# A change to a kernel

A Trainium2 kernel in raw Bass. Each change is traced through the code before it is run; then its result is given, and at the end why.

## The inputs

From the reference program:

~~~python
D_MODEL = 2048
BATCH = 1
SEQ = 256
DEPTH = 2
MEM_LEN = 256
N_MIXERS = 2
HEAD_DIM = 128
MIX_WIDTH = D_MODEL
CROSS_HEADS = 4
CROSS_WIDTH = CROSS_HEADS * HEAD_DIM
TOK_WIDTH = MIX_WIDTH - CROSS_WIDTH
CONV_WIDTH = 3
DIFF_HEAD_DIM = 64
DIFF_HEADS = TOK_WIDTH // (2 * DIFF_HEAD_DIM)
IN_WIDTH = 3 * TOK_WIDTH + CROSS_WIDTH + MIX_WIDTH
ROPE_THETA = 10000.0
RMS_EPS = 1e-6
Q_BLOCK = 128
NEG_BIG = -1e30
N_CONV_LAYERS = (DEPTH + 1) // 2
N_DIFF_LAYERS = DEPTH // 2
kernel_name = "hybrid_shortconv_diffattn_memxattn"
_drawn_inputs = setup_inputs
def setup_inputs(seed: int = 0) -> dict:
    key = jax.random.key(seed)
    ks = jax.random.split(key, 14)
    f32 = jnp.float32
    x = jax.random.normal(ks[0], (BATCH, SEQ, D_MODEL), f32)
    mem = jax.random.normal(ks[1], (BATCH, MEM_LEN, D_MODEL), f32)
    offsets = jax.random.randint(ks[2], (BATCH, 1), 0, 1024, dtype=jnp.int32)
    positions = offsets + jnp.arange(SEQ, dtype=jnp.int32)[None, :]
    pre_norm = 1.0 + 0.05 * jax.random.normal(ks[3], (DEPTH, D_MODEL), f32)
    post_norm = 1.0 + 0.05 * jax.random.normal(ks[4], (DEPTH, D_MODEL), f32)
    mem_norm = 1.0 + 0.05 * jax.random.normal(ks[5], (DEPTH, D_MODEL), f32)
    w_in = jax.random.normal(ks[6], (DEPTH, D_MODEL, IN_WIDTH), f32) * D_MODEL ** -0.5
    w_kv_mem = jax.random.normal(ks[7], (DEPTH, D_MODEL, 2 * CROSS_WIDTH), f32) * D_MODEL ** -0.5
    w_out = jax.random.normal(ks[8], (DEPTH, MIX_WIDTH, D_MODEL), f32) * MIX_WIDTH ** -0.5
    conv_w = jax.random.normal(ks[9], (N_CONV_LAYERS, TOK_WIDTH, CONV_WIDTH), f32) * CONV_WIDTH ** -0.5
    diff_lambda = 0.1 * jax.random.normal(ks[10], (N_DIFF_LAYERS, 4, DIFF_HEAD_DIM), f32)
    diff_subln = 1.0 + 0.05 * jax.random.normal(ks[11], (N_DIFF_LAYERS, 2 * DIFF_HEAD_DIM), f32)
    return {"x": x, "mem": mem, "positions": positions, "pre_norm": pre_norm,
            "post_norm": post_norm, "mem_norm": mem_norm, "w_in": w_in,
            "w_kv_mem": w_kv_mem, "w_out": w_out, "conv_w": conv_w,
            "diff_lambda": diff_lambda, "diff_subln": diff_subln}
def setup_inputs(seed=0):
    import zlib
    import numpy as np
    out = dict(_drawn_inputs(seed))
    spreads = {}
    factors = {'mem_norm': 8.0, 'diff_lambda': 4.473, 'diff_subln': 8.0}
    for name, (base, spread) in spreads.items():
        noise = np.random.default_rng([zlib.crc32(name.encode()), seed]).standard_normal(out[name].shape)
        drawn = base * np.exp(spread * noise) if base else spread * noise
        out[name] = __import__('jax').numpy.asarray(drawn.astype(out[name].dtype))
    for name, factor in factors.items():
        out[name] = (out[name] * factor).astype(out[name].dtype)
    return out
~~~

## The kernel

This version passes the check below. Parts that the changes do not touch are left out, as marked.

~~~python
import math
import numpy as np
import concourse.bass as bass
from concourse import mybir
D_MODEL, SEQ, MEM_LEN, DEPTH = 2048, 256, 256, 2
HEAD_DIM, CROSS_HEADS, DIFF_DIM, CONV_WIDTH = 128, 4, 64, 3
CROSS_WIDTH = CROSS_HEADS * HEAD_DIM
TOK_WIDTH = D_MODEL - CROSS_WIDTH
ROPE_THETA, RMS_EPS, NEG_BIG = 10000.0, 1e-6, -1e30
P = 128
KT = D_MODEL // P
TT = SEQ // P
BCOLS = 256
ACOLS = 512
UNIT = 1024
SLOTS = 4
B_UNITS = KT * BCOLS // UNIT
A_UNITS = KT * ACOLS // UNIT
B_KT = KT // B_UNITS
K_KT = UNIT // CROSS_WIDTH
A_KT = KT // A_UNITS
PAIRS = TOK_WIDTH // BCOLS
# ... lines 23 to 29 stand in the diff
ROUND = 1.5 * 2.0 ** 23
PI_BELOW = 3.1415925
G_KM0, U_KM0 = 0, 0
G_VM0, U_VM0 = 2, 8
# ... lines 34 to 47 stand in the diff
def columns_before(G, row_groups):
    return G - row_groups
class Steps:
    def __init__(self, eng, sem, base=0):
        self.eng, self.sem, self.base, self.n = eng, sem, base, 0
    def did(self, ins):
        ins.then_inc(self.sem, 1)
        self.n += 1
    def need(self):
        if isinstance(self.base, int) and self.base + self.n == 0:
            return
        self.eng.wait_ge(self.sem, self.base + self.n)
def build(nc, x_in, mem_in, positions, pre_norm, post_norm, mem_norm, w_in, w_kv_mem, w_out,
# ... lines 61 to 63 left out
    def sb(name, shape, dt=f32):
        return nc.alloc_sbuf_tensor(name, shape, dt).ap()
    XA = sb("hT_split", [P, KT, 2 * SEQ], f32r)
    xc_at = -(-nc.sbuf_base // 32) * 32
    XC = sb("branchT_split", [P, KT, 2 * SEQ], f32r)
# ... lines 69 to 72 left out
    xres = sb("x_residual", [P, TT, D_MODEL])
    S = sb("stage_area", [P, 2 * D_MODEL])
# ... lines 75 to 77 left out
    kmT = sb("kmT", [P, CROSS_HEADS, MEM_LEN])
    vm = sb("vm", [P, MEM_LEN // P, CROSS_WIDTH])
    qmT = sb("qmT", [P, CROSS_HEADS, SEQ])
    area = sb("layer0_area", [P, D_MODEL + 4])
    small = sb("small_terms", [P, 2, 256])
    xgate = sb("cross_gate0", [P, CROSS_HEADS, SEQ])
    ident = sb("ident", [P, P])
    mask = sb("causal_mask", [P, P])
    cosT = sb("cosT", [P, SEQ])
# ... lines 87 to 93 stand in the diff
    V = S[:, 0:TT * TOK_WIDTH].rearrange("p (t d) -> p t d", t=TT)
    tanh1 = S[:, 3072:3584].rearrange("p (c t) -> p c t", c=2)
    br1 = S[:, 3584:4096].rearrange("p (c t) -> p c t", c=2)
    xprob = [a[:, 0:2048].rearrange("p (h k) -> p h k", h=2 * CROSS_HEADS) for a in (S, L1)]
    xprobT = [a[:, 2048:4096].rearrange("p (h k) -> p h k", h=CROSS_HEADS) for a in (S, L1)]
# ... lines 99 to 102 left out
    sgate = [l1(2048).rearrange("p (c t) -> p c t", c=2), l1(2560).rearrange("p (c t) -> p c t", c=2)]
    prob = L1[:, 3072:4608].rearrange("p (h m k) -> p h m k", h=2, m=2)
    probT = L1[:, 4608:5376].rearrange("p (h k) -> p h k", h=2)
    o_sb = l1(5376).rearrange("p (g e) -> p g e", g=4)
    o_sq = l1(5888).rearrange("p (g e) -> p g e", g=4)
    val1 = l1(6400).rearrange("p (c t) -> p c t", c=2)
    gpost = area[:, 0:D_MODEL]
# ... lines 110 to 117 stand in the diff
    y_junk = [xg_flat[:, 0:512], xg_flat[:, 512:1024]]
    pos_i, lam_in = S[:, 3072:3328].bitcast(i32), S[:, 3328:3584]
    turns, neg = S[:, 3584:3840], S[:, 3840:4096]
    inv_freq, rope_sign, subg = cols[:, 0:1], cols[:, 1:2], cols[:, 2:3]
# ... lines 122 to 130 left out
    ps = nc.alloc_psum_tensor("psum", [P, 8, 512], f32).ap()
    def banks(s):
        return ps[:, 2 * s:2 * s + 2, :]
# ... lines 134 to 136 left out
    def sem(name):
        return nc.alloc_semaphore(name)
    raw_loaded = [sem(f"raw_loaded{i}") for i in range(SLOTS)]
    hi_ready, lo_ready = sem("hi_ready"), sem("lo_ready")
    unit_done, half_done = sem("unit_done"), sem("half_done")
    small_copied = sem("small_copied")
    bank_free = sem("bank_free")
    mem_loaded = [sem(f"mem_loaded{i}") for i in range(STEPS)]
    x_loaded, misc_loaded = [sem(f"x_loaded{i}") for i in range(TT)], sem("misc_loaded")
    x_again = sem("x_loaded_again")
# ... lines 147 to 161 left out
    xs_ready = sem("xs_ready")
    angle_ready, table_ready = sem("angle_ready"), sem("table_ready")
    km_ready = sem("km_ready")
    xs_done, xmax_ready, xexp_done, xprob_ready = (sem("xscore_done"), sem("xmax_ready"),
# ... lines 166 to 171 stand in the diff
    out_ready = sem("out_ready")
    part_ready, root_ready = sem("y_part_ready"), sem("y_root_ready")
    dve_step = sem("dve_step")
    X_SCALE, D_SCALE = HEAD_DIM ** -0.5, DIFF_DIM ** -0.5
# ... lines 176 to 178 left out
    def _(sp):
        def unit(u, slot, dst, src):
            if not isinstance(u, int) or u >= SLOTS:
                sp.wait_ge(lo_ready, u - SLOTS + 1)
            sp.dma_start(dst, src).then_inc(raw_loaded[slot], 16)
        def column_group(u, w, col, at={}):
            w = w.rearrange("(k p) n -> p k n", p=P)
            for n in range(B_UNITS):
                if n in at:
                    at[n]()
                unit(u + n, n % SLOTS, raw[:, n % SLOTS, :].rearrange("p (k c) -> p k c", k=B_KT),
                     w[:, B_KT * n:B_KT * (n + 1), bass.ds(col, BCOLS)])
        def row_group(u, w, col, order):
            w = w.rearrange("(k p) n -> p k n", p=P)
            for n, k in enumerate(order):
                unit(u + n, n % SLOTS, raw[:, n % SLOTS, :].rearrange("p (k c) -> p k c", k=A_KT),
                     w[:, k:k + A_KT, col:col + ACOLS])
        in_order = list(range(0, KT, A_KT))
        mem_v = mem_in[0].rearrange("(t p) d -> p t d", p=P)
        x_v = x_in[0].rearrange("(t p) d -> p t d", p=P)
        def load_mem(i):
            part = slice(2 * P * i, 2 * P * (i + 1))
            sp.dma_start(mem_raw[:, :, part], mem_v[:, :, part]).then_inc(mem_loaded[i], 16)
        def load_x(t):
            sp.dma_start(xres[:, t, :], x_v[:, t, :]).then_inc(x_loaded[t], 16)
# ... lines 204 to 211 stand in the diff
                load_mem(n)
                sp.dma_start(raw[:, n, 0:CROSS_WIDTH], w[:, 2 * n, :]).then_inc(unit_begun[n], 16)
                sp.dma_start(raw[:, n, CROSS_WIDTH:], w[:, 2 * n + 1, :]).then_inc(raw_loaded[n], 16)
            for n in range(2, STEPS):
# ... lines 216 to 220 left out
        def memory(l, u):
# ... lines 222 to 224 left out
            else:
                for i in range(2):
                    column_group(u + B_UNITS * i, w_kv_mem[l], BCOLS * i)
            row_group(u + 2 * B_UNITS, w_kv_mem[l], CROSS_WIDTH, in_order)
        memory(0, U_KM0)
        for i in range(2):
# ... lines 231 to 241 stand in the diff
        for g in range(3):
            row_group(U_V + A_UNITS * g, w_in[1], 2 * TOK_WIDTH + ACOLS * g, in_order)
        def swap_halves(G, src, dst, loaded):
            sp.wait_ge(bank_free, G + 1)
            for b in range(4):
                o = 32 * (b ^ 1)
                sp.dma_start(dst[32 * b:32 * b + 32, :], src[o:o + 32, :]).then_inc(loaded, 16)
        def pair(p, first=False):
            for g, col in enumerate((0, TOK_WIDTH, GATE_COL)):
                column_group(p * (3 * B_UNITS) + (U_PAIR + B_UNITS * g), w_in[1], p * BCOLS + col)
                if g == 0 and not first:
                    swap_halves(p * 3 + (G_PAIR - 2), kT, krot, krot_loaded)
            swap_halves(p * 3 + G_PAIR, qT, qrot, qrot_loaded)
        pair(0, first=True)
        with sp.Fori(1, PAIRS) as p:
            pair(p)
        column_group(U_XG1, w_in[1], XGATE_COL)
# ... lines 259 to 265 stand in the diff
        sp.wait_ge(out_stored, 16 * len(STORES))
    @block.gpsimd
    def _(pool):
        nc.gpsimd.memset(ident, 0.0).then_inc(ident_step, 1)
# ... lines 270 to 277 left out
    def _(pe):
        mm = nc.tensor.matmul
        def first_bank_wait(G):
            if not isinstance(G, int) or G >= 2:
                pe.wait_ge(bank_free, G - 1)
        def column_group(G, u, s, X, x_steps=None, at={}):
            first_bank_wait(G)
            for n in range(B_UNITS):
                if n in at:
                    at[n]()
                if x_steps is not None:
                    pe.wait_ge(tr_lo, x_steps + 2 * (n + 1))
                pe.wait_ge(lo_ready, u + n + 1)
                hi = whi[:, n % SLOTS, :].rearrange("p (k c) -> p k c", k=B_KT)
                lo = wlo[:, n % SLOTS, :].rearrange("p (k c) -> p k c", k=B_KT)
                for k in range(B_KT):
                    kt = B_KT * n + k
                    for c in range(2):
                        o = banks(s)[:, c, :]
                        mm(o, hi[:, k, P * c:P * (c + 1)], X[:, kt, :], start=kt == 0, stop=False)
                        last = mm(o[:, SEQ:], lo[:, k, P * c:P * (c + 1)], X[:, kt, 0:SEQ],
                                  start=False, stop=kt == KT - 1)
                last.then_inc(unit_done, 1)
        def first_keys(X):
# ... lines 302 to 309 left out
            for n in range(2):
# ... lines 311 to 316 left out
                k_tile(n, 1, range(4)).then_inc(unit_done, 1)
            for n in range(2, STEPS - 1):
# ... lines 319 to 323 left out
                last.then_inc(unit_done, 1)
# ... lines 325 to 330 left out
        def row_group(G, u, s, X, order, before=None, at={}, half_first=False):
            first_bank_wait(G)
            steps = [(n, (0, 1)) for n in range(A_UNITS)]
            if half_first:
                steps = steps[:-SLOTS] + [(n, (t,)) for t in range(TT) for n in range(A_UNITS - SLOTS, A_UNITS)]
            for n, tiles in steps:
                if 0 in tiles:
                    if n in at:
                        at[n]()
                    if before:
                        before(n)
                    pe.wait_ge(lo_ready, u + n + 1)
                hi = whi[:, n % SLOTS, :].rearrange("p (k c) -> p k c", k=A_KT)
                lo = wlo[:, n % SLOTS, :].rearrange("p (k c) -> p k c", k=A_KT)
                for k in range(A_KT):
                    for t in tiles:
                        k0 = order[n]
                        xh = X[:, k0 + k, P * t:P * (t + 1)]
                        xl = X[:, k0 + k, SEQ + P * t:SEQ + P * (t + 1)]
                        o = banks(s)[:, t, :]
                        first, final = n == 0 and k == 0, n == len(order) - 1 and k == A_KT - 1
                        mm(o, xl, hi[:, k, :], start=first, stop=False)
                        mm(o, xh, lo[:, k, :], start=False, stop=False)
                        last = mm(o, xh, hi[:, k, :], start=False, stop=final)
                if 1 in tiles:
                    last.then_inc(unit_done, 1)
                elif n == A_UNITS - 1:
                    last.then_inc(half_done, 1)
# ... lines 359 to 386 left out
        def cross_values(l):
            pe.wait_ge(xpt_ready, 4 * (l + 1))
            for h in range(CROSS_HEADS):
                for m in range(MEM_LEN // P):
                    last = mm(ps[:, 4 + h // 2, 256 * (h % 2):256 * (h % 2) + 256],
                              vm[:, m, P * h:P * (h + 1)], xprobT[l][:, h, 256 * m:256 * (m + 1)],
                              start=m == 0, stop=m == 1)
            last.then_inc(xo_done, 1)
        in_order = list(range(0, KT, A_KT))
# ... lines 396 to 401 left out
        nc.tensor.transpose(ps[:, 7, 0:32], mem_rows, ident[0:32, 0:32]).then_inc(norm_turned, 1)
# ... lines 403 to 407 left out
        def turns_of(first, steps, src, ready=None):
            def run():
                if ready:
                    ready()
                for n in steps:
                    turn(first + n, src)
# ... lines 414 to 417 left out
        def rows_turn():
# ... lines 419 to 421 left out
            nc.tensor.transpose(ps[:, 7, 256:288], pre_rows, ident[0:32, 0:32]).then_inc(norm_turned, 1)
# ... lines 423 to 429 left out
        row_group(G_VM0, U_VM0, 0, XB, in_order,
                  at={6: rows_turn, 7: turns_of(N_X, range(4), xres, x_ready)})
        column_group(G_QM0, U_QM0, 1, XA, x_steps=N_X, at={1: turns_of(N_X, range(4, 8), xres)})
        column_group(G_QM0 + 1, U_QM0 + B_UNITS, 0, XA)
        column_group(G_XG0, U_XG0, 1, XA)
        pe.wait_ge(bank_free, G_QM0 + 2)
# ... lines 436 to 447 stand in the diff
            def before(n):
                if n in counts:
                    pe.wait_ge(branch_ready, counts[n])
            return before
# ... lines 452 to 459 stand in the diff
        y_wait(3)
        column_group(G_KM1 + 1, U_KM1 + B_UNITS, (G_KM1 + 1) % 2, XB)
        row_group(G_VM1, U_VM1, G_VM1 % 2, XB, in_order,
                  at={1: turns_of(N_H1, range(4), y_all, lambda: pe.wait_ge(xs_ready, 4)),
# ... lines 464 to 466 left out
        for g in range(3):
            row_group(G_V + g, U_V + A_UNITS * g, (G_V + g) % 2, XA, in_order)
            if g == 0:
                pe.wait_ge(bank_free, G_QM1 + 2)
# ... lines 471 to 496 left out
        def diff_scores(p, first=False):
# ... lines 498 to 500 left out
            for h in range(2):
                for t in range(TT):
                    for m in range(2):
                        o, rows = (score0 if t == 0 else score1)[:, m, h, :], slice(DIFF_DIM * m, DIFF_DIM * (m + 1))
# ... lines 505 to 515 left out
        pair(1, (G_PAIR + 1) % 2, second=True)
        with pe.Fori(2, PAIRS, 2) as p:
            pair(p, G_PAIR % 2)
            pair(p + 1, (G_PAIR + 1) % 2)
# ... lines 520 to 530 stand in the diff
                      half_first=g == 3)
    @block.scalar
    def _(act):
        run = nc.scalar.activation
# ... lines 535 to 538 left out
        def high(u, n, n0=0):
            for i in range(n0, n):
                slot = i % SLOTS
                act.wait_ge(raw_loaded[slot], (u + (i - slot)) * (16 // SLOTS) + 16)
                if not isinstance(u, int) or u + i >= SLOTS:
                    act.wait_ge(unit_done, u + (i - SLOTS + 1))
                run(whi[:, slot, :], raw[:, slot, :], ACT.Copy).then_inc(hi_ready, 1)
        def take_small(G, u, s):
            act.wait_ge(unit_done, u + B_UNITS)
            if not isinstance(G, int) or G >= 1:
                act.wait_ge(bank_free, G)
            run(small, banks(s)[:, :, SEQ:], ACT.Copy).then_inc(small_copied, 1)
        def ahead(u, n, at):
            for i in range(n):
                if i in at:
                    at[i]()
                high(u + SLOTS, i + 1, i)
        def column_group(G, u, s, at={}):
            ahead(u, B_UNITS, at)
            take_small(G, u, s)
        def row_group(G, u, s, outs, scale=None, at={}):
            ahead(u, A_UNITS, at)
            act.wait_ge(unit_done, u + A_UNITS)
            act.wait_ge(bank_free, G)
            if scale is None:
                run(outs, banks(s), ACT.Copy).then_inc(bank_free, 1)
            else:
                run(outs[:, 0, :], banks(s)[:, 0, :], ACT.Copy, scale=scale[:, 0:1])
                run(outs[:, 1, :], banks(s)[:, 1, :], ACT.Copy, scale=scale[:, 1:2]).then_inc(bank_free, 1)
        def out_group(i, u, s, at={}):
            ahead(u, min(A_UNITS, UNITS - (u + SLOTS)), at)
            for t in range(TT):
                if i == 2 * 4 - 1 and t == 0:
                    act.wait_ge(half_done, 1)
                else:
                    act.wait_ge(unit_done, u + A_UNITS)
                if t == 1 and i < 7:
                    act.wait_ge(y_taken, i + 1)
                if i > 0:
                    act.wait_ge(y_squared, 2 * i + t - 1)
                c = 4 * t + i % 4
                run(y_junk[t], banks(s)[:, t, :], ACT.Square, accum_out=y_ss[:, c:c + 1])\
                    .then_inc(y_squared, 1)
                if i == 7:
                    act.wait_ge(part_ready, 1)
                    act.wait_ge(y_squared, 2 * i + t + 1)
                    run(y_root[:, t:t + 1], y_ss[:, c:c + 1], ACT.Sqrt, bias=y_part[:, t:t + 1], scale=1.0 / D_MODEL)\
                        .then_inc(root_ready, 1)
# ... lines 587 to 589 left out
        def squares(src, junk, dst, done):
            run(junk, src, ACT.Square, accum_out=dst).then_inc(done, 1)
        def turned(n, X, g0):
            act.wait_ge(tr_done, n + 1)
            for k in range(2):
                kt = 2 * (n % STEPS) + k
                last = run(X[:, kt, 0:256], ps[:, 4 + n % 4, 256 * k:256 * (k + 1)], ACT.Copy,
                           scale=gT[:, g0 + kt:g0 + kt + 1])
# ... lines 598 to 608 left out
        def cross_exp(l):
            act.wait_ge(xmax_ready, l + 1)
            for g in range(2 * CROSS_HEADS):
                run(xprob[l][:, g, :], ps[:, 4 + g // 2, 256 * (g % 2):256 * (g % 2) + 256], ACT.Exp,
                    bias=xnegmax[:, g:g + 1], scale=X_SCALE, accum_out=xsum[:, g:g + 1]).then_inc(xexp_done, 1)
        def cross_take(l):
            for h in range(CROSS_HEADS):
                act.wait_ge(xt_done, 4 * l + h + 1)
                run(xprobT[l][:, h, :], ps[:, 4 + h, :], ACT.Copy).then_inc(xpt_ready, 1)
        def steps_of(first, steps, X, g0):
            return lambda: [turned(first + n, X, g0) for n in steps]
        def half_squares(src, half, t, column, done):
            part = slice(half * (D_MODEL // 2), (half + 1) * (D_MODEL // 2))
            at = 4 * half + column
            run(sq_junk[:, t, :], src[:, t, part], ACT.Square, accum_out=half_ss[:, at:at + 1]).then_inc(done, 1)
# ... lines 624 to 630 left out
        def first_high(n, half):
            act.wait_ge(raw_loaded[n] if half else unit_begun[n], 16)
            part = slice(CROSS_WIDTH * half, CROSS_WIDTH * (half + 1))
            run(whi[:, n, part], raw[:, n, part], ACT.Copy).then_inc(hi_ready if half else hi_begun, 1)
# ... lines 635 to 653 left out
        def take_keys(i):
            act.wait_ge(*((unit_done, STEPS) if i else (keys_half, 1)))
            if i:
                act.wait_ge(bank_free, 1)
            run(small, banks(i)[:, :, SEQ:], ACT.Copy).then_inc(small_copied, 1)
# ... lines 659 to 664 left out
        high(STEPS, 3, 2)
        x_squares(1, 0)
        high(STEPS, 4, 3)
        x_squares(1, 1)
# ... lines 669 to 675 stand in the diff
        def tanh_of(G, src, dst):
            act.wait_ge(bank_free, G + 1)
            run(dst, src, ACT.Tanh, scale=0.5).then_inc(tanh_done, 1)
        column_group(G_XG0, U_XG0, 1)
        tanh_of(G_XG0, val0, xin)
        cross_exp(0)
# ... lines 682 to 696 stand in the diff
            squares(xres[:, t, :], y_all[:, t, :], ss[:, 2 + t:3 + t], x_squared)
        act.dma_start(gpost, post_norm[1:2, :].partition_broadcast(P)[:, 0, :]).then_inc(gpost_loaded, 16)
        column_group(G_KM1 + 1, U_KM1 + B_UNITS, (G_KM1 + 1) % 2)
        row_group(G_VM1, U_VM1, G_VM1 % 2, vm, scale=mem_rstd,
                  at={1: steps_of(N_H1, range(4), XA, KT), 4: steps_of(N_H1, range(4, 8), XA, KT)})
        act.wait_ge(tr_lo, N_H1 + STEPS)
        act.dma_start(pos_i, positions[0:1, :].partition_broadcast(P)[:, 0, :]).then_inc(late_loaded, 16)
# ... lines 704 to 707 left out
        def tables():
# ... lines 709 to 711 left out
            run(lam_exp, lam_dot, ACT.Exp).then_inc(table_ready, 1)
# ... lines 713 to 719 left out
        def take_weights(p):
            act.wait_ge(wt_done, p + 1)
            run(probT, ps[:, 4:6, 0:3 * P], ACT.Copy).then_inc(wt_ready, 1)
        def take_values(p):
            act.wait_ge(pv_done, p + 1)
            o = ps[:, 6, :].rearrange("p (g e) -> p g e", g=4)
            run(o_sb, o, ACT.Copy).then_inc(o_copied, 1)
            for g in range(4):
                run(o_sq[:, g, :], o[:, g, :], ACT.Square, accum_out=ss[:, 4 + g:5 + g]).then_inc(o_copied, 1)
# ... lines 729 to 757 left out
    def _(dve):
        V_ = nc.vector
        MULT, ADD, SUB, MAX, MIN = ALU.mult, ALU.add, ALU.subtract, ALU.max, ALU.min
# ... lines 761 to 766 left out
        def combine(G, columns, u, s, dst):
            dve.wait_ge(lo_ready, u + (SLOTS + B_UNITS))
            dve.wait_ge(small_copied, columns + 1)
            V_.tensor_tensor(dst, banks(s)[:, :, 0:SEQ], small, ADD).then_inc(bank_free, 1)
        def ahead(u, n, at, first=0):
            for i in range(first, n):
                if i in at:
                    at[i]()
                low(u + SLOTS, i + 1, i)
        def column_group(G, columns, u, s, dst, at={}):
            ahead(u, B_UNITS, at)
            combine(G, columns, u, s, dst)
        def row_group(u, at={}, first=0):
            ahead(u, min(A_UNITS, UNITS - (u + SLOTS)), at, first)
# ... lines 781 to 796 left out
        def rsqrt(st, dst, total, count, eps=None, between=None):
# ... lines 798 to 817 left out
        def split_branch(st, src, k):
            hi_v, lo_v = XC[:, k, 0:SEQ], XC[:, k, SEQ:]
            st.need()
            st.did(V_.tensor_scalar(hi_v, src, 1.0, None, MULT))
            st.need()
            V_.tensor_tensor(lo_v, src, hi_v.bitcast(f32), SUB).then_inc(branch_ready, 1)
        st = Steps(dve, dve_step)
        dve.wait_ge(norm_turned, 1)
        V_.tensor_copy(gT[:, 2 * KT:4 * KT], ps[:, 7, 0:32]).then_inc(norm_ready, 1)
# ... lines 827 to 829 left out
        def op(ins):
            st.did(ins)
            st.need()
# ... lines 833 to 872 left out
        def combine_keys(i, lows):
            dve.wait_ge(lo_ready, lows)
            dve.wait_ge(small_copied, i + 1)
            V_.tensor_tensor(kmT[:, 2 * i:2 * i + 2, :], banks(i)[:, :, 0:SEQ], small, ADD).then_inc(bank_free, 1)
# ... lines 877 to 883 left out
        def scale_keys(l):
            dve.wait_ge(bank_free, (G_KM0, G_KM1)[l] + 2)
            V_.tensor_tensor(kmT, kmT, row, MULT).then_inc(km_ready, 1)
        def take_row():
            dve.wait_ge(norm_turned, 2)
            dve.wait_ge(row_done, 1)
            V_.tensor_copy(gT[:, 0:2 * KT], ps[:, 7, 256:288]).then_inc(norm_ready, 1)
            V_.tensor_copy(mem_rstd_row, ps[:, 7, 0:256]).then_inc(row_copied, 1)
        def scale_x(dst):
            for t in range(TT):
                V_.tensor_scalar(dst[:, t, :], xres[:, t, :], x_rstd[:, t:t + 1], None, MULT).then_inc(xs_ready, 1)
        def scale_h1():
            dve.wait_ge(x_squared, 4 + TT)
# ... lines 897 to 899 left out
        def first_tokens():
            row_diagonals()
            scale_x(xres)
        row_group(U_VM0, first=2, at={2: first_tokens, 4: take_row, 6: steps_of(N_X, range(4), XA, 0)})
        column_group(G_QM0, 2, U_QM0, 1, qmT[:, 0:2, :], at={0: steps_of(N_X, range(4, 8), XA, 0)})
        dve.wait_ge(row_copied, 1)
        scale_keys(0)
# ... lines 907 to 914 stand in the diff
            return V_.scalar_tensor_tensor(dst, tanh, 1.0, gate, ADD, MULT)
        def cross_max(l):
            dve.wait_ge(xs_done, l + 1)
            op(V_.tensor_reduce(xmax, ps[:, 4:8, :].rearrange("p h (t k) -> p (h t) k", t=2), AX, MAX))
            V_.tensor_scalar(xnegmax, xmax, -X_SCALE, None, MULT).then_inc(xmax_ready, 1)
        def cross_normalise(l):
            dve.wait_ge(xexp_done, 8 * (l + 1))
            op(V_.reciprocal(xrcp, xsum))
            for g in range(8):
                last = V_.tensor_scalar(xprob[l][:, g, :], xprob[l][:, g, :], xrcp[:, g:g + 1], None, MULT)
                if g < 7:
                    st.did(last)
            last.then_inc(xprob_ready, 1)
        column_group(G_XG0, 4, U_XG0, 1, val0)
        op(silu_twice(1, xin, val0, xgate[:, 0:2, :]))
        cross_max(0)
# ... lines 931 to 969 stand in the diff
            dve.wait_ge(unit_done, u + A_UNITS)
            dve.wait_ge(gpost_loaded, 16 * (l + 1))
            part = slice(ACOLS * g, ACOLS * (g + 1))
            V_.tensor_tensor(y_all[:, 1, part], banks(s)[:, 1, :], gpost[:, part], MULT).then_inc(y_taken, 1)
            dve.wait_ge(y_squared, 2 * i + 1)
            V_.tensor_tensor(y_all[:, 0, part], banks(s)[:, 0, :], gpost[:, part], MULT).then_inc(bank_free, 1)
        def y_norm():
            op(V_.tensor_reduce(ss[:, 0:2], y_ss.rearrange("p (t g) -> p t g", t=TT), AX, ADD))
# ... lines 978 to 984 stand in the diff
        dve.wait_ge(x_again, 16)
# ... lines 986 to 999 stand in the diff
        cross_normalise(1)
        def angles():
            dve.wait_ge(late_loaded, 16 * 2)
# ... lines 1003 to 1024 left out
        dve.wait_ge(xo_done, 2)
        V_.tensor_copy(crossT1, cross_o).then_inc(xo_taken, 1)
# ... lines 1027 to 1031 left out
        def rope(st, loaded, loads, t, rot):
# ... lines 1033 to 1036 left out
            V_.tensor_tensor(t, t, rot, ADD).then_inc(rope_done, 1)
# ... lines 1038 to 1043 left out
        def out_take(st, p, parity):
            dve.wait_ge(n_done, p + 1)
            V_.scalar_tensor_tensor(br1, two(ps[:, 7, :]), subg, sgate[parity], MULT, MULT).then_inc(o_taken, 1)
# ... lines 1047 to 1058 left out
        def softmax_weights(st, p):
# ... lines 1060 to 1066 left out
            for h in range(2):
                for t in range(TT):
                    seg = slice(P * t, P * (1 + 2 * t))
                    last = V_.scalar_tensor_tensor(prob[:, h, 0, seg], prob[:, h, 1, seg],
                                                   rcp1[:, 2 * h + t:2 * h + t + 1], prob[:, h, 0, seg],
# ... lines 1072 to 1078 stand in the diff
                rope(st, krot_loaded, p * 64 + 64, kT, krot)
            in_query, in_keys, in_gate = {}, {}, {0: rope_queries, 3: rope_keys}
            if not first:
                in_query[1] = lambda: softmax_max(st, p - 1)
                in_query[2] = lambda: softmax_weights(st, p - 1)
                in_keys[3] = lambda: out_norm(st, p - 1)
                in_gate[2] = lambda: out_take(st, p - 1, 1 - parity)
            column_group(G, c, u, s, two(qT), at=in_query)
# ... lines 1087 to 1093 stand in the diff
            st = Steps(dve, dve_step, before_pairs + (p - 1) * (TWO_PAIR_STEPS // 2))
            pair(st, p, (G_PAIR + 1) % 2, 1)
            pair(st, p + 1, G_PAIR % 2, 0)
            assert st.n == TWO_PAIR_STEPS, st.n
        st = Steps(dve, dve_step, before_pairs + (PAIRS - 2) * (TWO_PAIR_STEPS // 2))
        pair(st, PAIRS - 1, (G_PAIR + 1) % 2, 1)
        def cross_branch(i, tanhs):
            G = G_XG1 + i
            dve.wait_ge(bank_free, G + 1)
# ... lines 1103 to 1115 stand in the diff
                      if g == 0 else {})
        def y_known():
            dve.wait_ge(y_squared, 14)
            op(V_.tensor_reduce(y_half, y_ss.rearrange("p (t g) -> p t g", t=TT)[:, :, 0:3], AX, ADD))
            V_.tensor_scalar(y_part, y_half, 1.0 / D_MODEL, RMS_EPS, MULT, ADD).then_inc(part_ready, 1)
# ... lines 1121 to 1133 left out
        def finish(t, lo_col, hi_col):
            cols_ = slice(lo_col, hi_col)
            V_.scalar_tensor_tensor(xres[:, t, cols_], y_all[:, t, cols_], y_rstd[:, t:t + 1],
                                    xres[:, t, cols_], MULT, ADD).then_inc(out_ready, 1)
        dve.wait_ge(bank_free, G_OUT1 + 3)
        dve.wait_ge(part_ready, 1)
        for t in range(TT):
            y_minus_half(t)
            if t == 1:
                dve.wait_ge(unit_done, UNITS)
# ... lines 1144 to 1171 left out
~~~

## The check

Each version is built for the chip and then run in the instruction-level simulator with its race detector on. The run must end, and the outputs must be finite and agree with the reference within bounds. A version can fail by a data race, a semaphore race, a deadlock, NaN or inf, wrong values, a read of memory that it has not written, or a refusal by the build. The simulator fills memory that was never written with NaN and refuses most reads of bytes that still belong to an earlier tile.

## Change 1, to the kernel above

~~~diff
--- before.py
+++ after.py
@@ -23,7 +23,10 @@
 QM_COL = 3 * TOK_WIDTH
 GATE_COL = QM_COL + CROSS_WIDTH
 XGATE_COL = GATE_COL + TOK_WIDTH
-OUT_ORDER = [0, 2, 4, 6, 8, 12, 14, 10]
+OUT0_ORDER = [0, 2, 4, 6, 12, 14, 8, 10]
+OUT1_ORDER = [0, 2, 4, 6, 8, 12, 14, 10]
+MIXES = TOK_WIDTH // ACOLS
+MIX_COLS = (0, 2 * TOK_WIDTH, TOK_WIDTH, QM_COL + CROSS_WIDTH)
 STORES = [(0, 0, 1024), (0, 1024, 2048)] + [(1, ACOLS * g, ACOLS * (g + 1)) for g in range(4)]
 LAMBDA_INIT = 0.8 - 0.6 * math.exp(-0.3 * 1)
 TWO_PI = (6.28125, 2029 / 2 ** 20, 2 * math.pi - 6.28125 - 2029 / 2 ** 20)
@@ -34,14 +37,14 @@
 G_QM0, U_QM0 = 3, 16
 G_XG0, U_XG0 = 5, 24
 G_MIX, U_MIX = 7, 32
-G_OUT0, U_OUT0 = 31, 128
-G_KM1, U_KM1 = 35, 160
-G_VM1, U_VM1 = 37, 168
-G_QM1, U_QM1 = 38, 176
-G_V, U_V = 40, 184
-G_PAIR, U_PAIR = 43, 208
-G_XG1, U_XG1 = 61, 280
-G_OUT1, U_OUT1 = 63, 288
+G_OUT0, U_OUT0 = 19, 128
+G_KM1, U_KM1 = 23, 160
+G_VM1, U_VM1 = 25, 168
+G_QM1, U_QM1 = 26, 176
+G_V, U_V = 28, 184
+G_PAIR, U_PAIR = 31, 208
+G_XG1, U_XG1 = 49, 280
+G_OUT1, U_OUT1 = 51, 288
 UNITS = U_OUT1 + 4 * A_UNITS
 STEPS = KT // 2
 N_MEM0, N_X, N_H1 = 0, STEPS, 2 * STEPS
@@ -87,7 +90,6 @@
     sinT = sb("sinT", [P, SEQ])
     mem_rstd_row = sb("mem_rstd_row", [P, MEM_LEN])
     gT = sb("normT", [P, 2 * DEPTH * KT])
-    convw = sb("convw", [P, 2 * PAIRS * CONV_WIDTH])
     cols = sb("columns", [P, 96])
     mem_raw = S.rearrange("p (t d) -> p t d", t=TT)
     y_all = S.rearrange("p (t d) -> p t d", t=TT)
@@ -110,8 +112,12 @@
     sq_junk = gpost.rearrange("p (t d) -> p t d", t=TT)
     xin = area[:, 0:512].rearrange("p (c t) -> p c t", c=2)
     val0 = area[:, 512:1024].rearrange("p (c t) -> p c t", c=2)
-    conv = area[:, 1024:1536].rearrange("p (c t) -> p c t", c=2)
-    upad = area[:, 1536:2052].rearrange("p (c t) -> p c t", c=2)
+    def rows(a):
+        return a.rearrange("p (t c) -> p t c", t=TT)
+    xres_flat = xres.rearrange("p t d -> p (t d)")
+    tap_slots = [xres_flat[:, 1536 * i:1536 * (i + 1)] for i in range(2)]
+    x_rows, tanh_rows = rows(xres_flat[:, 3072:4096]), rows(area[:, 0:1024])
+    u0, u1, u2, b_rows = (rows(S[:, 1024 * i:1024 * (i + 1)]) for i in range(4))
     xg_flat = xgate.rearrange("p h t -> p (h t)")
     mem_rows, pre_rows = xg_flat[0:32, 0:128], xg_flat[0:32, 128:256]
     diag, ones = xg_flat[:, 640:896], xg_flat[:, 896:1024]
@@ -166,6 +172,8 @@
                                                    sem("xexp_done"), sem("xprob_ready"))
     xt_done, xpt_ready, xo_done, xo_taken = sem("xturn_done"), sem("xprobT_ready"), sem("xout_done"), sem("xout_taken")
     tanh_done, branch_ready = sem("tanh_done"), sem("branch_ready")
+    u_shifted, taps_loaded = sem("u_shifted"), sem("conv_taps_loaded")
+    b_ready, b_turned, b_hi = sem("branch_rows_ready"), sem("branch_rows_turned"), sem("branch_hi")
     rope_done, s_done, max_ready, exp_done = sem("rope_done"), sem("score_done"), sem("max_ready"), sem("exp_done")
     w_ready, wt_done, wt_ready = sem("weights_ready"), sem("weights_turned"), sem("weightsT_ready")
     pv_done, o_copied, on_ready, n_done, o_taken = sem("pv_done"), sem("o_copied"), sem("o_normed"), sem("o_turned"), sem("o_taken")
@@ -204,8 +212,6 @@
         def load_rest():
             sp.dma_start(cols[:, 0:2], rope_consts).then_inc(misc_loaded, 16)
             sp.dma_start(subg_raw, diff_subln[0].rearrange("(p a) -> p a", a=1)).then_inc(misc_loaded, 16)
-            sp.dma_start(convw.rearrange("p (t k) -> p t k", k=CONV_WIDTH),
-                         conv_w[0].rearrange("(t p) k -> p t k", p=P)).then_inc(misc_loaded, 16)
         def first_keys(w):
             w = w.rearrange("(k p) n -> p k n", p=P)[:, :, 0:CROSS_WIDTH]
             for n in range(2):
@@ -231,11 +237,18 @@
             column_group(U_QM0 + B_UNITS * i, w_in[0], QM_COL + BCOLS * i)
         for i in range(2):
             column_group(U_XG0 + B_UNITS * i, w_in[0], XGATE_COL + BCOLS * i)
-        with sp.Fori(0, PAIRS) as j:
-            for g, col in enumerate((0, 2 * TOK_WIDTH, TOK_WIDTH, GATE_COL)):
-                column_group(j * (4 * B_UNITS) + (U_MIX + B_UNITS * g), w_in[0], j * BCOLS + col)
+        def shift_tokens(j):
+            sp.wait_ge(bank_free, G_MIX + 4 * j + 2)
+            for by, to in ((1, u1), (2, u2)):
+                sp.dma_start(to[by:P, :, :], u0[0:P - by, :, :]).then_inc(u_shifted, 16)
+                sp.dma_start(to[0:by, 1, :], u0[P - by:P, 0, :]).then_inc(u_shifted, 16)
+        for j in range(MIXES):
+            for g, col in enumerate(MIX_COLS):
+                row_group(U_MIX + A_UNITS * (4 * j + g), w_in[0], ACOLS * j + col, in_order)
+                if g == 2:
+                    shift_tokens(j)
         for g in range(4):
-            row_group(U_OUT0 + A_UNITS * g, w_out[0], ACOLS * g, OUT_ORDER)
+            row_group(U_OUT0 + A_UNITS * g, w_out[0], ACOLS * g, OUT0_ORDER)
         memory(1, U_KM1)
         for i in range(2):
             column_group(U_QM1 + B_UNITS * i, w_in[1], QM_COL + BCOLS * i)
@@ -259,7 +272,7 @@
         swap_halves(G_PAIR + 3 * PAIRS - 2, kT, krot, krot_loaded)
         column_group(U_XG1 + B_UNITS, w_in[1], XGATE_COL + BCOLS)
         for g in range(4):
-            row_group(U_OUT1 + A_UNITS * g, w_out[1], ACOLS * g, OUT_ORDER)
+            row_group(U_OUT1 + A_UNITS * g, w_out[1], ACOLS * g, OUT1_ORDER)
         for n, (t, lo_col, hi_col) in enumerate(STORES):
             sp.wait_ge(out_ready, n + 1)
             sp.dma_start(out[0, P * t:P * (t + 1), lo_col:hi_col], xres[:, t, lo_col:hi_col]).then_inc(out_stored, 16)
@@ -436,12 +449,22 @@
         cross_scores(0)
         column_group(G_XG0 + 1, U_XG0 + B_UNITS, 0, XA)
         cross_turn(0)
-        with pe.Fori(0, PAIRS) as j:
+        def first_cross_values():
+            pe.wait_ge(bank_free, G_VM0 + 1)
+            cross_values(0)
+        def branch_turn(j):
+            pe.wait_ge(b_ready, j + 1)
+            pe.wait_ge(branch_ready, j + 1)
+            for c in range(4):
+                for t in range(TT):
+                    last = nc.tensor.transpose(ps[:, 4 + c // 2, 256 * (c % 2) + P * t:256 * (c % 2) + P * (t + 1)],
+                                               b_rows[:, t, P * c:P * (c + 1)], ident)
+            last.then_inc(b_turned, 1)
+        for j in range(MIXES):
             for g in range(4):
-                column_group(j * 4 + (G_MIX + g), j * (4 * B_UNITS) + (U_MIX + B_UNITS * g),
-                             (G_MIX + g) % 2, XA)
-        pe.wait_ge(bank_free, G_VM0 + 1)
-        cross_values(0)
+                G = G_MIX + 4 * j + g
+                at = {} if g else {3: lambda: branch_turn(j - 1)} if j else {4: first_cross_values}
+                row_group(G, U_MIX + A_UNITS * (4 * j + g), G % 2, XA, in_order, at=at)
         def y_wait(i):
             pe.wait_ge(y_squared, 2 * i + 2)
         def branch_wait(counts):
@@ -452,8 +475,9 @@
         for g in range(4):
             if g >= 2:
                 y_wait(g - 2)
-            row_group(G_OUT0 + g, U_OUT0 + A_UNITS * g, (G_OUT0 + g) % 2, XC, OUT_ORDER,
-                      before=branch_wait({0: PAIRS - 1, 5: PAIRS + 1}))
+            row_group(G_OUT0 + g, U_OUT0 + A_UNITS * g, (G_OUT0 + g) % 2, XC, OUT0_ORDER,
+                      before=branch_wait({0: MIXES, 6: MIXES + 1}),
+                      at={3: lambda: branch_turn(MIXES - 1)} if g == 0 else {})
         y_wait(2)
         pe.wait_ge(mem1_lo, STEPS)
         column_group(G_KM1, U_KM1, G_KM1 % 2, XB)
@@ -520,11 +544,11 @@
         column_group(G_XG1, U_XG1, G_XG1 % 2, XA, at={1: lambda: diff_scores(PAIRS - 1)})
         column_group(G_XG1 + 1, U_XG1 + B_UNITS, (G_XG1 + 1) % 2, XA,
                      at={2: lambda: diff_turn(PAIRS - 1), 3: lambda: diff_values(PAIRS - 1)})
-        done0 = PAIRS + 1
+        done0 = MIXES + 1
         for g in range(4):
             if g >= 2:
                 y_wait(4 + g - 2)
-            row_group(G_OUT1 + g, U_OUT1 + A_UNITS * g, (G_OUT1 + g) % 2, XC, OUT_ORDER,
+            row_group(G_OUT1 + g, U_OUT1 + A_UNITS * g, (G_OUT1 + g) % 2, XC, OUT1_ORDER,
                       before=branch_wait({0: done0 + PAIRS - 1, 5: done0 + PAIRS, 6: done0 + PAIRS + 1,
                                           7: done0 + PAIRS + 2}),
                       at={4: lambda: diff_out_turn(PAIRS - 1)} if g == 0 else {},
@@ -669,7 +693,11 @@
         row_group(G_VM0, U_VM0, 0, vm, scale=mem_rstd, at={6: steps_of(N_X, range(4), XA, 0)})
         column_group(G_QM0, U_QM0, 1, at={0: steps_of(N_X, range(4, 8), XA, 0)})
         act.wait_ge(tr_lo, N_X + STEPS)
-        act.dma_start(xres, x_in[0].rearrange("(t p) d -> p t d", p=P)).then_inc(x_again, 16)
+        def load_taps(j):
+            taps = conv_w[0:1, ACOLS * j:ACOLS * (j + 1), :].rearrange("l c k -> l (c k)")
+            act.dma_start(tap_slots[j % 2], taps.partition_broadcast(P)[:, 0, :]).then_inc(taps_loaded, 16)
+        for j in range(2):
+            load_taps(j)
         scaled_again(range(4))
         column_group(G_QM0 + 1, U_QM0 + B_UNITS, 0)
         scaled_again(range(4, 8))
@@ -682,15 +710,30 @@
         column_group(G_XG0 + 1, U_XG0 + B_UNITS, 0)
         tanh_of(G_XG0 + 1, val0, xin)
         cross_take(0)
-        with act.Fori(0, PAIRS) as j:
+        def branch_high(j):
+            act.wait_ge(b_turned, j + 1)
+            run(XC[:, 4 * j:4 * j + 4, 0:SEQ], ps[:, 4:6, :].rearrange("p b (h t) -> p (b h) t", h=2), ACT.Copy)\
+                .then_inc(b_hi, 1)
+        def last_taps():
+            act.wait_ge(bank_free, G_MIX + 3)
+            load_taps(2)
+        for j in range(MIXES):
             for g in range(4):
-                G = j * 4 + (G_MIX + g)
-                column_group(G, j * (4 * B_UNITS) + (U_MIX + B_UNITS * g), (G_MIX + g) % 2)
-            tanh_of(G, val0, xin)
-        act.wait_ge(branch_ready, PAIRS + 1)
+                G, u = G_MIX + 4 * j + g, U_MIX + A_UNITS * (4 * j + g)
+                if g == 0:
+                    row_group(G, u, G % 2, x_rows, at={4: lambda: branch_high(j - 1)} if j else {})
+                else:
+                    ahead(u, A_UNITS, {2: last_taps} if (j, g) == (1, 1) else {})
+                if g == 3:
+                    act.wait_ge(unit_done, u + A_UNITS)
+                    act.wait_ge(bank_free, G)
+                    run(tanh_rows, banks(G % 2), ACT.Tanh, scale=0.5).then_inc(tanh_done, 1)
+        act.wait_ge(bank_free, G_OUT0)
+        act.dma_start(xres, x_in[0].rearrange("(t p) d -> p t d", p=P)).then_inc(x_again, 16)
         act.dma_start(gpost, post_norm[0:1, :].partition_broadcast(P)[:, 0, :]).then_inc(gpost_loaded, 16)
         for g in range(4):
-            out_group(g, U_OUT0 + A_UNITS * g, (G_OUT0 + g) % 2)
+            out_group(g, U_OUT0 + A_UNITS * g, (G_OUT0 + g) % 2,
+                      at={4: lambda: branch_high(MIXES - 1)} if g == 0 else {})
         column_group(G_KM1, U_KM1, G_KM1 % 2)
         for t in range(TT):
             act.wait_ge(x_new, t + 1)
@@ -907,8 +950,7 @@
         scaled_again(range(4))
         column_group(G_QM0 + 1, 3, U_QM0 + B_UNITS, 0, qmT[:, 2:4, :])
         scaled_again(range(4, 8))
-        dve.wait_ge(misc_loaded, 16 * 3)
-        op(V_.memset(upad[:, :, 0:2], 0.0))
+        dve.wait_ge(misc_loaded, 16 * 2)
         op(V_.tensor_scalar(subg, subg_raw, 0.5 * (1.0 - LAMBDA_INIT), None, MULT))
         def silu_twice(tanhs, tanh, gate, dst):
             dve.wait_ge(tanh_done, tanhs)
@@ -931,39 +973,52 @@
         cross_normalise(0)
         column_group(G_XG0 + 1, 5, U_XG0 + B_UNITS, 0, val0)
         op(silu_twice(2, xin, val0, xgate[:, 2:4, :]))
-        before_mix, MIX_STEPS = st.n, 11
-        with dve.Fori(0, PAIRS) as j:
-            st = Steps(dve, dve_step, before_mix + j * MIX_STEPS)
-            G, c, u = j * 4 + G_MIX, j * 4 + columns_before(G_MIX, 1), j * (4 * B_UNITS) + U_MIX
-            def mixer_group(g, dst):
-                column_group(G + g, c + g, u + B_UNITS * g, (G_MIX + g) % 2, dst)
-                dve.wait_ge(bank_free, G + (g + 1))
-            mixer_group(0, xin)
-            mixer_group(1, val0)
-            st.did(V_.tensor_tensor(upad[:, :, 2:], val0, xin, MULT))
-            st.need()
-            for i in range(CONV_WIDTH):
-                for t in range(2):
-                    tap = convw[:, bass.ds(j * (2 * CONV_WIDTH) + (CONV_WIDTH * t + i), 1)]
-                    uk = upad[:, t, i:i + SEQ]
-                    if i == 0:
-                        st.did(V_.tensor_scalar(conv[:, t, :], uk, tap, None, MULT))
-                    else:
-                        st.did(V_.scalar_tensor_tensor(conv[:, t, :], uk, tap, conv[:, t, :], MULT, ADD))
-                st.need()
-            mixer_group(2, val0)
-            st.did(V_.tensor_tensor(conv, conv, val0, MULT))
-            mixer_group(3, val0)
-            st.did(silu_twice(j + 3, xin, val0, val0))
-            st.need()
-            st.did(V_.scalar_tensor_tensor(val0, val0, 0.5, conv, MULT, MULT))
-            split_branch(st, val0, bass.ds(j * 2, 2))
-            assert st.n == MIX_STEPS, st.n
-        st = Steps(dve, dve_step, before_mix + PAIRS * MIX_STEPS)
-        dve.wait_ge(xo_done, 1)
         cross_o = ps[:, 4:6, :].rearrange("p b (h t) -> p (b h) t", h=2)
-        op(V_.scalar_tensor_tensor(xg_flat, ps[:, 4:6, :].rearrange("p b c -> p (b c)"), 0.5, xg_flat, MULT, MULT))
-        split_branch(st, xgate, slice(12, 16))
+        def first_cross_branch():
+            dve.wait_ge(xo_done, 1)
+            op(V_.scalar_tensor_tensor(xg_flat, ps[:, 4:6, :].rearrange("p b c -> p (b c)"), 0.5, xg_flat, MULT, MULT))
+            split_branch(st, xgate, slice(12, 16))
+            st.did(V_.memset(u1[0:1, 0, :], 0.0))
+            st.did(V_.memset(u2[0:2, 0, :], 0.0))
+        def branch_low(j):
+            dve.wait_ge(b_hi, j + 1)
+            V_.tensor_tensor(XC[:, 4 * j:4 * j + 4, SEQ:], cross_o, XC[:, 4 * j:4 * j + 4, 0:SEQ].bitcast(f32), SUB)\
+              .then_inc(branch_ready, 1)
+        def tap(j, k):
+            return tap_slots[j % 2].rearrange("p (c k) -> p k c", k=CONV_WIDTH)[:, k, :]\
+                .unsqueeze(1).broadcast_to([P, TT, ACOLS])
+        def conv_before(j):
+            dve.wait_ge(taps_loaded, 16 * (j + 1))
+            dve.wait_ge(u_shifted, 64 * (j + 1))
+            st.need()
+            st.did(V_.tensor_tensor(u1, u1, tap(j, 1), MULT))
+            st.did(V_.tensor_tensor(u2, u2, tap(j, 0), MULT))
+        def conv_now(j):
+            st.did(V_.tensor_tensor(u0, u0, tap(j, 2), MULT))
+            st.need()
+            st.did(V_.tensor_tensor(u1, u1, u2, ADD))
+        def conv_sum():
+            st.need()
+            st.did(V_.tensor_tensor(u0, u0, u1, ADD))
+        for j in range(MIXES):
+            G, u = G_MIX + 4 * j, U_MIX + 4 * A_UNITS * j
+            row_group(u, at={5: lambda: branch_low(j - 1)} if j else {6: first_cross_branch})
+            row_group(u + A_UNITS)
+            dve.wait_ge(unit_done, u + 2 * A_UNITS)
+            dve.wait_ge(bank_free, G + 1)
+            V_.tensor_tensor(u0, banks((G + 1) % 2), x_rows, MULT).then_inc(bank_free, 1)
+            row_group(u + 2 * A_UNITS, at={4: lambda: conv_before(j), 5: lambda: conv_now(j), 6: conv_sum})
+            dve.wait_ge(unit_done, u + 3 * A_UNITS)
+            st.need()
+            V_.tensor_tensor(u0, banks(G % 2), u0, MULT).then_inc(bank_free, 1)
+            row_group(u + 3 * A_UNITS)
+            dve.wait_ge(unit_done, u + 4 * A_UNITS)
+            if j:
+                dve.wait_ge(b_turned, j)
+            dve.wait_ge(tanh_done, 3 + j)
+            V_.scalar_tensor_tensor(b_rows, tanh_rows, 1.0, banks((G + 3) % 2), ADD, MULT).then_inc(bank_free, 1)
+            dve.wait_ge(bank_free, G + 4)
+            V_.scalar_tensor_tensor(b_rows, b_rows, 0.5, u0, MULT, MULT).then_inc(b_ready, 1)
         def out_group(i, u, s, at={}):
             row_group(u, at)
             g, l = i % 4, i // 4
@@ -978,7 +1033,8 @@
             rsqrt(st, y_rstd, ss[:, 0:2], D_MODEL)
             st.need()
         for g in range(4):
-            out_group(g, U_OUT0 + A_UNITS * g, (G_OUT0 + g) % 2)
+            out_group(g, U_OUT0 + A_UNITS * g, (G_OUT0 + g) % 2,
+                      at={5: lambda: branch_low(MIXES - 1)} if g == 0 else {})
         dve.wait_ge(y_squared, 8)
         dve.wait_ge(bank_free, G_OUT0 + 4)
         y_norm()
@@ -986,14 +1042,14 @@
         def add_y(t):
             V_.scalar_tensor_tensor(xres[:, t, :], y_all[:, t, :], y_rstd[:, t:t + 1], xres[:, t, :], MULT, ADD)\
               .then_inc(x_new, 1)
-        column_group(G_KM1, columns_before(G_KM1, 5), U_KM1, G_KM1 % 2, kmT[:, 0:2, :],
+        column_group(G_KM1, columns_before(G_KM1, 17), U_KM1, G_KM1 % 2, kmT[:, 0:2, :],
                      at={1: lambda: add_y(0), 2: lambda: add_y(1)})
-        column_group(G_KM1 + 1, columns_before(G_KM1, 5) + 1, U_KM1 + B_UNITS, (G_KM1 + 1) % 2, kmT[:, 2:4, :],
+        column_group(G_KM1 + 1, columns_before(G_KM1, 17) + 1, U_KM1 + B_UNITS, (G_KM1 + 1) % 2, kmT[:, 2:4, :],
                      at={2: scale_h1})
         scale_keys(1)
         row_group(U_VM1, at={1: steps_of(N_H1, range(4), XA, KT), 4: steps_of(N_H1, range(4, 8), XA, KT)})
         for i in range(2):
-            column_group(G_QM1 + i, columns_before(G_QM1, 6) + i, U_QM1 + B_UNITS * i, (G_QM1 + i) % 2,
+            column_group(G_QM1 + i, columns_before(G_QM1, 18) + i, U_QM1 + B_UNITS * i, (G_QM1 + i) % 2,
                          qmT[:, 2 * i:2 * i + 2, :])
         row_group(U_V)
         cross_max(1)
@@ -1072,7 +1128,7 @@
                                                    MULT, ADD)
             last.then_inc(w_ready, 1)
         def pair(st, p, s, parity, first=False):
-            G, c, u = p * 3 + G_PAIR, p * 3 + columns_before(G_PAIR, 9), p * (3 * B_UNITS) + U_PAIR
+            G, c, u = p * 3 + G_PAIR, p * 3 + columns_before(G_PAIR, 21), p * (3 * B_UNITS) + U_PAIR
             def rope_queries():
                 rope(st, qrot_loaded, p * 64 + 64, qT, qrot)
             def rope_keys():
@@ -1087,7 +1143,7 @@
             column_group(G + 1, c + 1, u + B_UNITS, 1 - s, two(kT), at=in_keys)
             column_group(G + 2, c + 2, u + 2 * B_UNITS, s, val1, at=in_gate)
             dve.wait_ge(bank_free, G + 3)
-            st.did(silu_twice(p + (PAIRS + 3), tanh1, val1, sgate[parity]))
+            st.did(silu_twice(p + (MIXES + 3), tanh1, val1, sgate[parity]))
         pair(st, 0, G_PAIR % 2, 0, first=True)
         before_pairs, TWO_PAIR_STEPS = st.base + st.n, 2 * (4 + 12 + 1 + 8)
         with dve.Fori(1, PAIRS - 1, 2) as p:
@@ -1103,13 +1159,13 @@
             op(silu_twice(tanhs, tanh1, val1, val1))
             op(V_.scalar_tensor_tensor(val1, val1, 0.5, crossT1[:, 2 * i:2 * i + 2, :], MULT, MULT))
             split_branch(st, val1, slice(12 + 2 * i, 14 + 2 * i))
-        columns = columns_before(G_XG1, 9)
+        columns = columns_before(G_XG1, 21)
         column_group(G_XG1, columns, U_XG1, G_XG1 % 2, val1,
                      at={1: lambda: softmax_max(st, PAIRS - 1), 2: lambda: softmax_weights(st, PAIRS - 1)})
-        cross_branch(0, 2 * PAIRS + 3)
+        cross_branch(0, MIXES + PAIRS + 3)
         column_group(G_XG1 + 1, columns + 1, U_XG1 + B_UNITS, (G_XG1 + 1) % 2, val1,
                      at={3: lambda: out_norm(st, PAIRS - 1)})
-        cross_branch(1, 2 * PAIRS + 4)
+        cross_branch(1, MIXES + PAIRS + 4)
         for g in range(3):
             out_group(4 + g, U_OUT1 + A_UNITS * g, (G_OUT1 + g) % 2,
                       at={4: lambda: out_take(st, PAIRS - 1, 1)}
~~~

### Trace

1. Hunks in order.
- Constants: two output orders, `MIXES` = 3, `MIX_COLS`, G numbers down by 12 from `G_OUT0` on.
- Buffers: `convw`, `conv`, `upad` go. `tap_slots` are xres_flat 0:1536 and 1536:3072, `x_rows` 3072:4096, `tanh_rows` area 0:1024. `u0,u1,u2,b_rows` are four 1024-column parts of `S`.
- Semaphores: `u_shifted, taps_loaded, b_ready, b_turned, b_hi` are new.
- SP: the convw load goes. Row groups replace column groups, `shift_tokens` is added, and layer 0 uses `OUT0_ORDER`.
- PE: `first_cross_values`, `branch_turn` into banks 4 and 5, new branch waits.
- ACT: the x reload moves later. `load_taps`, `branch_high`, `last_taps` and row-wise tanh are added.
- DVE: misc count 2, row-layout conv, `branch_low`, new column and tanh counts.

2. Numbering. The mix has 3*4 = 12 groups of 8 units, so G runs 7..18 and units 32..127, giving 19 and 128. Row groups before `G_KM1` = 23 are 1+12+4 = 17, leaving 6 column groups (KM0, QM0, XG0, two each). The 18 adds VM1 and the 21 adds three V groups. tanh counts are 2 from XG0 and 3 from the mix, so pair 0 needs 6 = `MIXES + 3` and the last cross branch needs 2+3+6+2 = 13 = `MIXES + PAIRS + 4`. All agree.

3. Conv arithmetic. Token is 128t+p. `to[by:P] <- u0[0:P-by]` and `to[0:by, 1] <- u0[P-by:P, 0]` shift by `by`. Rows `u1[0:1,0]` and `u2[0:2,0]` are zeroed once. Do they stay zero? The in-place multiply gives 0; u1+u2 at token 0 is 0; u2's two rows are only multiplied, and u1 row 1 is reloaded by the shift. Taps 0, 1, 2 meet delays 2, 1, 0, as in the removed loop. The gate is (tanh+1)*gate*0.5*conv, the same product.

4. Reuse of `S`. xprob[0] and xprobT[0] lie there. `first_cross_branch` waits `xo_done` 1 before the memsets, and u0 is first written later on DVE, so PE's reads are over. The shift DMAs wait `bank_free` 7+4j+2, which follows that u0 write. Their destinations exclude the memset rows, and `conv_before` has `st.need()` for those.

5. u0 hazards for j=0. DVE writes u0 and raises `bank_free` to 9. SP then issues four DMAs; DVE waits `u_shifted` 64, the full total of everything issued. `conv_now` overwrites u0 only after that wait. At j=1 the shifts wait for 13, which follows the j=0 sum through the `st.need()` before the group 2 multiply. No partial count is used here.

6. Does `bank_free` have a single incrementer order? Group G: ACT waits G. Group G+1: DVE waits G+1. Group G+2: `u_shifted` implies G+2. Group G+3: `tanh_done` follows ACT's wait for the G+3 count. Each increment is ordered after the last; j=2 ends at 19.

7. Deadlock around `shift_tokens`. SP has issued all eight units of g=2 first, the last needing lows through that group's unit 3, which DVE makes in g=1's `row_group`. DVE's `at=4` wait needs nothing that SP issues after the shifts. It proceeds. For the output group, PE turns at n=3, ACT splits at 4 (needs unit_done for n=0..3), DVE at 5, and PE waits `branch_ready` 4 at n=6. `OUT0_ORDER` puts tiles 8..11 at n=6, 7, so the earlier steps need only count 3. It closes.

8. Banks 4 and 5 and b_rows. `branch_turn(j)` waits `b_ready` j+1 and `branch_ready` j+1, so DVE's preceding read of those banks has finished. ACT reads after `b_turned`, DVE after `b_hi`. b_rows is rewritten only after `b_turned` j. PSUM inputs are one per DVE instruction, each paired with SBUF, which is legal.

9. x_rows, tanh_rows and the reload. ACT writes x_rows for j+1 after waiting `bank_free` G, past its reader. The x reload and gpost wait 19, after the last x_rows, tap and tanh_rows reads. DVE waits `x_again` before adding y.

10. Taps. ACT runs
`for j in range(2): load_taps(j)`
and each does `.then_inc(taps_loaded, 16)`. Nothing on ACT waits between them, so both DMAs are in flight on one semaphore. DVE then does `dve.wait_ge(taps_loaded, 16 * (j + 1))`: at j=0 it waits for 16 while up to 32 can arrive. Can load 1's increments meet it? The Trainium skill's DMA page says each SDMA engine posts its own +1, completion is not FIFO per issuing engine, and two DMAs in flight sharing a semaphore can let a wait pass before the first has landed. So some of the 16 may be load 1's, and slot 0 is then read with no order behind it.

11. Does another line order load 1 after that wait, or load 0 before it? The waits between are on `raw_loaded`, `unit_done`, `bank_free` and `u_shifted`; none of the printed ones observes a tap DMA. Much time passes, so values would likely be right, but no dependency exists.

12. Middle and last trips. `last_taps` at (1,1) waits `bank_free` 10, after DVE's wait for 16 but not after load 1. DVE's wait for 32 at j=1 may therefore be met by loads 0 and 2 as well. At j=2 the wait is 48, the full total, which is sound. `raw_loaded[slot]`, `mem_loaded[i]` and `x_loaded[t]` use one semaphore per in-flight transfer; `misc_loaded` is waited at its full total.

13. Weighing. Arithmetic, slots, banks and progress close. The one open place is `taps_loaded`: at j=0 a wait for 16 can be met by increments of two unordered DMAs, and again for 32 at j=1. The ambiguous wait is the cause, with a data race on the tap slot as its consequence. The forecast is a report of a semaphore race on `taps_loaded`. What remains uncertain is whether the detector treats two DMAs from one queue as ordered.

Verdict before the run: it fails with a semaphore race (chance of passing: 17 in 100).

### Result

The version failed with a semaphore race.

~~~text
SemaphoreRace: DVE (I-7356) waits for semaphore $169 conv_taps_loaded >= 16, which can be met by Activation (I-5789) (incremented it to 16) and also by Activation (I-5790) (incremented it to 32): on hardware the wait may pass after either.
~~~

## Trying a fix

Steps 10 and 12 found it: I-5789 and I-5790 are likely `load_taps(0)` and `load_taps(1)`, I-7356 the wait for 16 at j=0. Each tap slot needs its own semaphore; `u_shifted` and `misc_loaded` are already waited for at full totals.

~~~diff
--- before.py
+++ after.py
@@ -173,5 +173,5 @@
     xt_done, xpt_ready, xo_done, xo_taken = sem("xturn_done"), sem("xprobT_ready"), sem("xout_done"), sem("xout_taken")
     tanh_done, branch_ready = sem("tanh_done"), sem("branch_ready")
-    u_shifted, taps_loaded = sem("u_shifted"), sem("conv_taps_loaded")
+    u_shifted, taps_loaded = sem("u_shifted"), [sem(f"conv_taps_loaded{i}") for i in range(2)]
     b_ready, b_turned, b_hi = sem("branch_rows_ready"), sem("branch_rows_turned"), sem("branch_hi")
     rope_done, s_done, max_ready, exp_done = sem("rope_done"), sem("score_done"), sem("max_ready"), sem("exp_done")
@@ -696,5 +696,5 @@
         def load_taps(j):
             taps = conv_w[0:1, ACOLS * j:ACOLS * (j + 1), :].rearrange("l c k -> l (c k)")
-            act.dma_start(tap_slots[j % 2], taps.partition_broadcast(P)[:, 0, :]).then_inc(taps_loaded, 16)
+            act.dma_start(tap_slots[j % 2], taps.partition_broadcast(P)[:, 0, :]).then_inc(taps_loaded[j % 2], 16)
         for j in range(2):
             load_taps(j)
@@ -989,5 +989,5 @@
                 .unsqueeze(1).broadcast_to([P, TT, ACOLS])
         def conv_before(j):
-            dve.wait_ge(taps_loaded, 16 * (j + 1))
+            dve.wait_ge(taps_loaded[j % 2], 16 * (j // 2 + 1))
             dve.wait_ge(u_shifted, 64 * (j + 1))
             st.need()
~~~

The waits become slot 0 at 16, slot 1 at 16, slot 0 at 32. Load 2 follows `bank_free` 10, which DVE raises after its first slot 0 wait and its tap reads, so no wait has two candidates. One more semaphore is allocated. The main risk is a second fault in the new row-layout mix that the first report hid; its orderings otherwise close. Chance of passing: 85 in 100.

The patched version passed the check.

The run confirms that one semaphore for each tap slot closes the race; the patched version was not run on a chip. The patch cures the fault. Loads 0 and 1 may still be in flight together, so no overlap is given up, and the cost is one more semaphore. Slot 0's wait for 16 relies on the existing `bank_free` wait in `last_taps`, which keeps load 2 after it; its wait for 32 counts both loads of that slot. The printed lines show no other place to mend.

## Why change 1 failed

The Trainium skill's page on DMA gives the rule: each participating SDMA engine's share finishes independently, completion is not FIFO per issuing engine, and only a copy's full count shows that all its data has landed. Before the change the taps came with the `misc_loaded` copies, and DVE waited for all 48. A chip is exposed too, since no dependency orders the read. Much work lies between load and wait, so a bad result there may be rare; not run.

The trace in hindsight. The forecast before the run of change 1 was right, and step 10 decided it. Step 11 says "The waits between are on `raw_loaded`, `unit_done`, `bank_free` and `u_shifted`". That list is short: printed code between also waits on `lo_ready`, `small_copied`, `tanh_done`, `xmax_ready`, `xexp_done` and `xo_done`, among others. None of these observes a tap copy, so its conclusion stands.

The result settles step 13's doubt for this wait: the increments of the two copies from ACT's queue are not taken as ordered. Step 12's second ambiguity, loads 0 and 2 meeting the wait for 32, is not named by the message. The patched version removes it through `taps_loaded[j % 2]`, since only load 1 increments slot 1's semaphore.

To carry over. When a change issues several DMAs onto one semaphore, compare each wait with the total of all increments that can be in flight by then; a wait below that total does not show which copy landed, even when all come from one queue, unless each increment that it does not count is ordered after the wait or after the increments that it counts.
